# Storage of the first down-projection weight operands across the up/down boundary, and the layout order of the down-phase pool

A Trainium2 kernel in Tile, reviewed for correctness before it was run.

## The reference

~~~python
import math
import jax, jax.numpy as jnp
from jax import lax
import numpy as np
D_MODEL = 1024
BATCH = 1
SEQ = 1024
DEPTH = 1
NSA_HEADS = 8
NSA_KV_HEADS = 2
NSA_GROUP = NSA_HEADS // NSA_KV_HEADS
HEAD_DIM = 64
CMP_BLOCK = 32
CMP_STRIDE = 16
CMP_HIDDEN = 256
SEL_BLOCK = 64
SEL_TOPK = 8
WINDOW = 256
WIN_QBLOCK = 128
FORCE_SCORE = 1.0e4
RET_HEADS = 4
RET_QK_DIM = 64
RET_V_DIM = 128
RET_CHUNK = 128
D_FF = 4 * D_MODEL
ROPE_THETA = 10000.0
EPS = 1e-6
NEG_INF = -1.0e30
NSA_Q_DIM = NSA_HEADS * HEAD_DIM
NSA_KV_DIM = NSA_KV_HEADS * HEAD_DIM
NSA_GATE_DIM = 3 * NSA_HEADS
RET_QK_WIDTH = RET_HEADS * RET_QK_DIM
RET_V_WIDTH = RET_HEADS * RET_V_DIM
MIX_WIDTH = NSA_Q_DIM + RET_V_WIDTH
IN_SIZES = [NSA_Q_DIM, NSA_KV_DIM, NSA_KV_DIM, NSA_KV_DIM, NSA_KV_DIM, NSA_KV_DIM, NSA_KV_DIM,
            NSA_GATE_DIM, RET_QK_WIDTH, RET_QK_WIDTH, RET_V_WIDTH, RET_V_WIDTH]
IN_WIDTH = sum(IN_SIZES)
kernel_name = "hybrid_nsa_retention_sqrelu"
def rms_norm(x, w):
    xf = x.astype(jnp.float32)
    y = xf * lax.rsqrt(jnp.mean(xf * xf, axis=-1, keepdims=True) + EPS)
    return (y * w.astype(jnp.float32)).astype(x.dtype)
def rope(x, pos):
    half = x.shape[-1] // 2
    inv = ROPE_THETA ** (-jnp.arange(half, dtype=jnp.float32) / half)
    ang = pos.astype(jnp.float32)[:, None] * inv[None, :]
    cos, sin = jnp.cos(ang), jnp.sin(ang)
    xf = x.astype(jnp.float32)
    x1, x2 = xf[..., :half], xf[..., half:]
    return jnp.concatenate([x1 * cos - x2 * sin, x2 * cos + x1 * sin], axis=-1).astype(x.dtype)
def masked_softmax(s, mask):
    s = jnp.where(mask, s.astype(jnp.float32), NEG_INF)
    p = jax.nn.softmax(s, axis=-1)
    return jnp.where(mask, p, 0.0)
def compress(blocks, w1, w2):
    b, g, n, l, d = blocks.shape
    return jax.nn.silu(blocks.reshape(b, g, n, l * d) @ w1) @ w2
def nsa_mixer(q, kc, vc, ks, vs, kw, vw, gates, q_norm_w, k_norm_w,
              cmp_pe_k, cmp_pe_v, cmp_wk1, cmp_wk2, cmp_wv1, cmp_wv2):
    B, S, _ = q.shape
    G, R, dh = NSA_KV_HEADS, NSA_GROUP, HEAD_DIM
    pos = jnp.arange(S)
    scale = dh ** -0.5
    q = q.reshape(B, S, G, R, dh).transpose(0, 2, 3, 1, 4)
    q = rope(rms_norm(q, q_norm_w), pos)
    def prep_k(k, w):
        k = k.reshape(B, S, G, dh).transpose(0, 2, 1, 3)
        return rope(rms_norm(k, w), pos)
    def prep_v(v):
        return v.reshape(B, S, G, dh).transpose(0, 2, 1, 3)
    kc, ks, kw = prep_k(kc, k_norm_w[0]), prep_k(ks, k_norm_w[1]), prep_k(kw, k_norm_w[2])
    vc, vs, vw = prep_v(vc), prep_v(vs), prep_v(vw)
    n_cmp = (S - CMP_BLOCK) // CMP_STRIDE + 1
    c_start = jnp.arange(n_cmp) * CMP_STRIDE
    cidx = c_start[:, None] + jnp.arange(CMP_BLOCK)[None, :]
    k_cmp = compress(kc[:, :, cidx] + cmp_pe_k, cmp_wk1, cmp_wk2)
    v_cmp = compress(vc[:, :, cidx] + cmp_pe_v, cmp_wv1, cmp_wv2)
    s_cmp = jnp.einsum('bgrqd,bgcd->bgrqc', q, k_cmp) * scale
    cmask = (c_start + CMP_BLOCK - 1)[None, :] <= pos[:, None]
    p_cmp = masked_softmax(s_cmp, cmask)
    o_cmp = jnp.einsum('bgrqc,bgcd->bgrqd', p_cmp.astype(v_cmp.dtype), v_cmp)
    n_blk = S // SEL_BLOCK
    jb = jnp.arange(n_blk)
    overlap = ((c_start[:, None] < (jb[None, :] + 1) * SEL_BLOCK)
               & (c_start[:, None] + CMP_BLOCK > jb[None, :] * SEL_BLOCK)).astype(jnp.float32)
    p_slc = jnp.einsum('bgrqc,cj->bgqj', p_cmp, overlap)
    cur = pos // SEL_BLOCK
    forced = (jb[None, :] == 0) | (jb[None, :] == cur[:, None]) | (jb[None, :] == cur[:, None] - 1)
    valid = jb[None, :] <= cur[:, None]
    score = jnp.where(forced, FORCE_SCORE, jnp.where(valid, p_slc, -1.0))
    n_sel = min(SEL_TOPK, n_blk)
    _, sel_idx = lax.top_k(score, n_sel)
    k_blocks = ks.reshape(B, G, n_blk, SEL_BLOCK, dh)
    v_blocks = vs.reshape(B, G, n_blk, SEL_BLOCK, dh)
    nq = S // SEL_BLOCK
    q_b = jnp.moveaxis(q.reshape(B, G, R, nq, SEL_BLOCK, dh), 3, 0)
    idx_b = jnp.moveaxis(sel_idx.reshape(B, G, nq, SEL_BLOCK, n_sel), 2, 0)
    t_b = pos.reshape(nq, SEL_BLOCK)
    bi = jnp.arange(B)[:, None, None, None]
    gi = jnp.arange(G)[None, :, None, None]
    n_keys = n_sel * SEL_BLOCK
    def sel_block(args):
        qc, ic, tc = args
        ksel = k_blocks[bi, gi, ic]
        vsel = v_blocks[bi, gi, ic]
        s = jnp.einsum('bgrqd,bgqnkd->bgrqnk', qc, ksel) * scale
        kpos = ic[..., None] * SEL_BLOCK + jnp.arange(SEL_BLOCK)
        mask = (kpos <= tc[None, None, :, None, None])[:, :, None]
        p = masked_softmax(s.reshape(B, G, R, SEL_BLOCK, n_keys),
                           mask.reshape(B, G, 1, SEL_BLOCK, n_keys))
        return jnp.einsum('bgrqk,bgqkd->bgrqd', p.astype(vsel.dtype),
                          vsel.reshape(B, G, SEL_BLOCK, n_keys, dh))
    o_sel = lax.map(sel_block, (q_b, idx_b, t_b))
    o_sel = jnp.moveaxis(o_sel, 0, 3).reshape(B, G, R, S, dh)
    nw = S // WIN_QBLOCK
    n_wk = WIN_QBLOCK + WINDOW
    widx = jnp.arange(nw)[:, None] * WIN_QBLOCK + jnp.arange(n_wk)[None, :]
    pad = ((0, 0), (0, 0), (WINDOW, 0), (0, 0))
    kwin = jnp.pad(kw, pad)[:, :, widx]
    vwin = jnp.pad(vw, pad)[:, :, widx]
    kpos = widx - WINDOW
    qw = q.reshape(B, G, R, nw, WIN_QBLOCK, dh)
    s_w = jnp.einsum('bgrcqd,bgckd->bgrcqk', qw, kwin) * scale
    tq = pos.reshape(nw, WIN_QBLOCK)
    diff = tq[:, :, None] - kpos[:, None, :]
    wmask = (diff >= 0) & (diff < WINDOW) & (kpos[:, None, :] >= 0)
    p_w = masked_softmax(s_w, wmask)
    o_win = jnp.einsum('bgrcqk,bgckd->bgrcqd', p_w.astype(vwin.dtype), vwin).reshape(B, G, R, S, dh)
    g = jax.nn.sigmoid(gates.astype(jnp.float32)).reshape(B, S, 3, G, R)
    g = g.transpose(2, 0, 3, 4, 1)[..., None].astype(q.dtype)
    o = g[0] * o_cmp + g[1] * o_sel + g[2] * o_win
    return o.transpose(0, 3, 1, 2, 4).reshape(B, S, NSA_Q_DIM)
def retention_mixer(q, k, v, gate, ret_norm_w):
    B, S, _ = q.shape
    H, dk, dv, C = RET_HEADS, RET_QK_DIM, RET_V_DIM, RET_CHUNK
    out_dtype = q.dtype
    pos = jnp.arange(S)
    q = rope(q.reshape(B, S, H, dk).transpose(0, 2, 1, 3), pos).astype(jnp.float32)
    k = (rope(k.reshape(B, S, H, dk).transpose(0, 2, 1, 3), pos).astype(jnp.float32)) * (dk ** -0.5)
    v = v.reshape(B, S, H, dv).transpose(0, 2, 1, 3).astype(jnp.float32)
    log_gamma = jnp.log(1.0 - 2.0 ** (-5.0 - jnp.arange(H, dtype=jnp.float32)))
    i = jnp.arange(C)
    d_int = i[:, None] - i[None, :]
    dmat = jnp.where(d_int >= 0,
                     jnp.exp(log_gamma[:, None, None] * jnp.maximum(d_int, 0).astype(jnp.float32)), 0.0)
    xi = jnp.exp(log_gamma[:, None] * (i + 1).astype(jnp.float32))[..., None]
    zeta = jnp.exp(log_gamma[:, None] * (C - 1 - i).astype(jnp.float32))[..., None]
    gamma_c = jnp.exp(log_gamma * C)[:, None, None]
    nc = S // C
    to_chunks = lambda t: jnp.moveaxis(t.reshape(B, H, nc, C, t.shape[-1]), 2, 0)
    def step(state, inp):
        qc, kc, vc = inp
        inner = jnp.einsum('bhqd,bhkd->bhqk', qc, kc) * dmat
        y = (jnp.einsum('bhqk,bhkv->bhqv', inner, vc)
             + jnp.einsum('bhqd,bhdv->bhqv', qc, state) * xi)
        state = gamma_c * state + jnp.einsum('bhkd,bhkv->bhdv', kc * zeta, vc)
        return state, y
    state0 = jnp.zeros((B, H, dk, dv), jnp.float32)
    _, y = lax.scan(step, state0, (to_chunks(q), to_chunks(k), to_chunks(v)))
    y = jnp.moveaxis(y, 0, 2).reshape(B, H, S, dv)
    mu = jnp.mean(y, axis=-1, keepdims=True)
    var = jnp.mean(jnp.square(y - mu), axis=-1, keepdims=True)
    y = (y - mu) * lax.rsqrt(var + EPS) * ret_norm_w.astype(jnp.float32)[None, :, None, :]
    y = y.transpose(0, 2, 1, 3).reshape(B, S, RET_V_WIDTH)
    return (jax.nn.silu(gate.astype(jnp.float32)) * y).astype(out_dtype)
def setup_inputs(seed: int = 0) -> dict:
    key = jax.random.key(seed)
    ks = jax.random.split(key, 16)
    nrm = lambda k, shape, s: jax.random.normal(k, shape, jnp.float32) * s
    L = DEPTH
    return {
        "x": nrm(ks[0], (BATCH, SEQ, D_MODEL), 1.0),
        "ln1_w": 1.0 + nrm(ks[1], (L, D_MODEL), 0.02),
        "w_in": nrm(ks[2], (L, D_MODEL, IN_WIDTH), D_MODEL ** -0.5),
        "q_norm_w": 1.0 + nrm(ks[3], (L, HEAD_DIM), 0.02),
        "k_norm_w": 1.0 + nrm(ks[4], (L, 3, HEAD_DIM), 0.02),
        "cmp_pe_k": nrm(ks[5], (L, CMP_BLOCK, HEAD_DIM), 0.02),
        "cmp_pe_v": nrm(ks[6], (L, CMP_BLOCK, HEAD_DIM), 0.02),
        "cmp_wk1": nrm(ks[7], (L, CMP_BLOCK * HEAD_DIM, CMP_HIDDEN), (CMP_BLOCK * HEAD_DIM) ** -0.5),
        "cmp_wk2": nrm(ks[8], (L, CMP_HIDDEN, HEAD_DIM), CMP_HIDDEN ** -0.5),
        "cmp_wv1": nrm(ks[9], (L, CMP_BLOCK * HEAD_DIM, CMP_HIDDEN), (CMP_BLOCK * HEAD_DIM) ** -0.5),
        "cmp_wv2": nrm(ks[10], (L, CMP_HIDDEN, HEAD_DIM), CMP_HIDDEN ** -0.5),
        "ret_norm_w": 1.0 + nrm(ks[11], (L, RET_HEADS, RET_V_DIM), 0.02),
        "w_out": nrm(ks[12], (L, MIX_WIDTH, D_MODEL), MIX_WIDTH ** -0.5),
        "ln2_w": 1.0 + nrm(ks[13], (L, D_MODEL), 0.02),
        "w_up": nrm(ks[14], (L, D_MODEL, D_FF), D_MODEL ** -0.5),
        "w_down": nrm(ks[15], (L, D_FF, D_MODEL), D_FF ** -0.5),
    }
def reference(x, ln1_w, w_in, q_norm_w, k_norm_w, cmp_pe_k, cmp_pe_v, cmp_wk1, cmp_wk2,
              cmp_wv1, cmp_wv2, ret_norm_w, w_out, ln2_w, w_up, w_down):
    split_points = [int(p) for p in np.cumsum(IN_SIZES)[:-1]]
    h = x
    for l in range(DEPTH):
        xn = rms_norm(h, ln1_w[l])
        proj = xn @ w_in[l]
        (nq_, nkc, nvc, nks, nvs, nkw, nvw, ngate,
         rq, rk, rv, rg) = jnp.split(proj, split_points, axis=-1)
        o_nsa = nsa_mixer(nq_, nkc, nvc, nks, nvs, nkw, nvw, ngate, q_norm_w[l], k_norm_w[l],
                          cmp_pe_k[l], cmp_pe_v[l], cmp_wk1[l], cmp_wk2[l], cmp_wv1[l], cmp_wv2[l])
        o_ret = retention_mixer(rq, rk, rv, rg, ret_norm_w[l])
        mix = jnp.concatenate([o_nsa, o_ret], axis=-1)
        h = h + mix @ w_out[l]
        hn = rms_norm(h, ln2_w[l])
        h = h + jnp.square(jax.nn.relu(hn @ w_up[l])) @ w_down[l]
    return h
_drawn_inputs = setup_inputs
def setup_inputs(seed=0):
    import zlib
    import numpy as np
    out = dict(_drawn_inputs(seed))
    spreads = {}
    factors = {'ln1_w': 2.973,
     'q_norm_w': 8.0,
     'k_norm_w': 8.0,
     'cmp_pe_k': 26.662,
     'cmp_pe_v': 64.0,
     'ret_norm_w': 6.565,
     'ln2_w': 9.545}
    for name, (base, spread) in spreads.items():
        noise = np.random.default_rng([zlib.crc32(name.encode()), seed]).standard_normal(out[name].shape)
        drawn = base * np.exp(spread * noise) if base else spread * noise
        out[name] = __import__('jax').numpy.asarray(drawn.astype(out[name].dtype))
    for name, factor in factors.items():
        out[name] = (out[name] * factor).astype(out[name].dtype)
    return out
~~~

## The kernel before

This version passed the check below.

Parts that the change does not touch are left out, as marked.

~~~python
import itertools
import math
from contextlib import ExitStack, nullcontext
import numpy as np
import concourse.bass as bass
import concourse.tile as tile
from concourse import mybir
from concourse._compat import with_exitstack
F32 = mybir.dt.float32
F32R = mybir.dt.float32r
I32 = mybir.dt.int32
AF = mybir.ActivationFunctionType
ALU = mybir.AluOpType
AX = mybir.AxisListType
PSUM = bass.MemoryType.PSUM
DRAM = bass.MemoryType.DRAM
S = 1024
D = 1024
NK = 8
NH = 8
NT = 8
FF = 4096
EPS = 1e-6
BIG = 1.0e30
WBUF, RBUF, XBUF, VBUF, PBUF, TBUF = 6, 2, 6, 2, 5, 4
SB, WOR, RL, RT = 3, 2, 5, 3
CR, RR, RR2, RATE = 0.5, 0.7, 1.0, [0.85, 0.6, 0.45, 0.4, 0.5, 0.6, 0.55, 0.4, 1.0]
BANKS = {"A1": [0, 1, 2, 3, 4], "M1": [5, 6], "C1": [7], "S2": [5, 6, 7], "T2": [0, 1, 2], "O2": [3], "A2": [4],
         "S3": [5, 6], "M3": [0, 1, 2], "A3": [4, 7, 3], "A4": [4, 7, 3, 5, 6, 2], "R4": [0, 1], "UX": [0, 1, 2], "UY": [3, 4, 7], "UZ": [5, 6], "DX": [2, 0, 1], "DY": [3, 4], "DZ": [5, 6, 7]}
PIECES = ["C", "KW", "Q0", "Q1", "RQ", "RK", "RVA", "RVB", "RG0", "RG1"]
TAB = {"C": 0, "KW": 1, "Q0": 1, "Q1": 1, "RQ": 2, "RK": 3}
WCOL = {"C": 16, "KW": 18, "Q0": 20, "Q1": 20}
RETW = 22
NVEC = 26
# ... lines 35 to 75 left out
def hybrid_layer(ctx, tc, xT, x, wfm, wv, vecs, pe, w1, w2, w_out, w_up, w_down,
                 ident_d, bones_d, tabs, cmask_d, cau_d, win_d, tri_d, rowm_d, selc_d, out):
    nc = tc.nc
    dram = ctx.enter_context(tc.tile_pool(name="dram", bufs=1, space=DRAM))
    top = ctx.enter_context(tc.tile_pool(name="top", bufs=1))
    cst = ctx.enter_context(tc.tile_pool(name="cst", side="right", bufs=1))
# ... lines 82 to 84 left out
    banks = ctx.enter_context(tc.tile_pool(name="banks", reuse_waits="tile", bufs=1, space=PSUM))
    class Ring:
# ... lines 87 to 90 left out
        def tile(self, shape, dtype, name, tag=None):
            return banks.tile(shape, dtype, name=name, tag=f"bank{next(self.banks)}")
    def const(name, src, shape, pool):
        t = pool.tile(shape, F32, name=name)
        nc.gpsimd.dma_start(t, src)
        return t
    vec = top.tile([128, NVEC], F32, name="vec")
    nc.sync.dma_start(vec, vecs)
    ones = top.tile([128, 128], F32, name="ones")
    nc.vector.memset(ones, 1.0)
    dC = dram.tile([128, 2, 2, S + 64], F32R, name="dC")
    dK = dram.tile([128, 2, 2, S], F32R, name="dK")
    dQ = [dram.tile([128, 2, 2, S], F32R, name=f"dQ{g}") for g in range(2)]
    dRQ = dram.tile([128, 2, 2, S], F32R, name="dRQ")
    dRK = dram.tile([128, 2, 2, S], F32R, name="dRK")
    dRV = [dram.tile([NT, 128, 2, 2, 128], F32R, name=f"dRV{j}") for j in range(2)]
    dRG = [dram.tile([NT, 128, 2, 128], F32, name=f"dRG{j}") for j in range(2)]
    dV = dram.tile([NT, 128, 4, 2, 64], F32R, name="dV")
    dH = [dram.tile([128, S], F32, name=f"dH{o}") for o in range(NK)]
    dU = [[dram.tile([128, 2, 512], F32R, name=f"dU{p}{n}") for n in range(7)] for p in range(16)]
    dMix = [dram.tile([128, 2, S], F32R, name=f"dMix{j}") for j in range(4)]
    r1 = cst.tile([128, NT + 56], F32, name="r1")[:, :NT]
    r1sq = cst.tile([128, NT], F32, name="r1sq")
    nr1 = cst.tile([128, NT], F32, name="nr1")
    r1sq64 = cst.tile([128, NT], F32, name="r1sq64")
    gates = cst.tile([128, NT, 24], F32, name="gates")
    kcy = cst.tile([128, 2, 2, 64], F32R, name="kcy")
    vcs = [cst.tile([128, 2, 2, 64], F32R, name=f"vcs{g}") for g in range(2)]
# ... lines 119 to 128 left out
    def rsqrt(pool, v, shape, tag):
        y = pool.tile(shape, F32, name=tag + "_y", tag=tag + "_y")
        a = pool.tile(shape, F32, name=tag + "_a", tag=tag + "_a")
# ... lines 132 to 138 left out
    xp = st.enter_context(tc.tile_pool(name="xp", reuse_waits="tile", bufs=1))
    wp = st.enter_context(tc.tile_pool(name="wp", reuse_waits="tile", bufs=WBUF))
    stage = ExitStack()
    sb = stage.enter_context(tc.tile_pool(name="sb", reuse_waits="tile", bufs=2))
    xhi = [xp.tile([128, S], F32R, name=f"xhi{k}") for k in range(NK)]
    xlo = [xp.tile([128, S], F32R, name=f"xlo{k}") for k in range(NK)]
# ... lines 145 to 151 left out
    def load_chunk(name, c):
# ... lines 153 to 155 left out
        raw = wp.tile([128, 560], F32, name=f"wr_{name}{c}", tag="wraw", bufs=RBUF)
        hi = wp.tile([128, 560], F32R, name=f"wh_{name}{c}", tag="whi")
        lo = wp.tile([128, 560], F32R, name=f"wl_{name}{c}", tag="wlo")
# ... lines 159 to 162 left out
    def prep_x(k):
        raw = xr.tile([128, S], F32, name=f"xraw{k}", tag="raw")
# ... lines 165 to 171 left out
    def add_squares(k, raw, acc):
        sq = acc if k == 0 else xr.tile([128, S], F32, name=f"xsq{k}", tag="xsq", bufs=2)
# ... lines 174 to 176 left out
    def stats(acc):
        ssum = pms.tile([128, NT], F32, name="ssum", tag="pt")
# ... lines 179 to 192 left out
    def load_tables(name):
        if name in TAB:
            for half in range(2):
                if (TAB[name], half) not in tables:
                    tab = tables[TAB[name], half] = sb.tile([128, 2, 512], F32, name=f"tab_{name}{half}", tag="tab")
                    nc.sync.dma_start(tab, tabs[TAB[name], half])
    def drain_rope(name, half, pA, pB):
# ... lines 200 to 203 left out
        t1 = sb.tile([128, 512], F32, name=f"t1_{name}{half}", tag="t1")
        t2 = sb.tile([128, 512], F32, name=f"t2_{name}{half}", tag="t2", bufs=1)
        t3 = sb.tile([128, 512], F32, name=f"t3_{name}{half}", tag="t3")
        t4 = sb.tile([128, 512], F32, name=f"t4_{name}{half}", tag="t4", bufs=1)
        if name in WCOL:
            raw = sb.tile([128, 2, 512], F32, name=f"raw_{name}{half}", tag="raw")
            sq = sb.tile([128, 2, 512], F32, name=f"sq_{name}{half}", tag="sq", bufs=1)
# ... lines 211 to 213 left out
            ss = pms.tile([128, 4, 4], F32, name=f"ss_{name}{half}", tag="pt")
# ... lines 215 to 217 left out
            s = sb.tile([128, 4, 4], F32, name=f"s_{name}{half}", tag="s")
# ... lines 219 to 227 left out
            sw = sb.tile([128, 16, 32], F32, name=f"sw_{name}{half}", tag="sw", bufs=1)
            nc.vector.tensor_copy(sw, s.rearrange("p t h -> p (t h)")[:, :, None].broadcast_to([128, 16, 32]))
            bc = pms.tile([128, 512], F32, name=f"bc_{name}{half}", tag="pt")
# ... lines 231 to 245 left out
        for j, o in ((0, t1), (1, t3)):
            stg = sb.tile([128, 2, 512], F32R, name=f"stg_{name}{half}{j}", tag="stg", bufs=SB)
# ... lines 248 to 250 left out
    def fm_piece(name, pp=None):
        load_tables(name)
        pp = pp or {}
        for t in range(2):
            for h in range(2):
                if (t, h) in pp:
                    continue
                p = pp[t, h] = pacc.tile([128, 512], F32, name=f"a_{name}{t}{h}", tag="acc")
# ... lines 259 to 267 left out
    def tm_piece(name):
        n = 280 if name == "V" else 256
        for t in range(NT):
            p = pacc.tile([128, 512], F32, name=f"a_{name}{t}", tag="acc")
# ... lines 272 to 282 left out
            if name[:2] == "RG":
                g = wp.tile([128, 2, 128], F32, name=f"g{name}{t}", tag="vs", bufs=VBUF)
# ... lines 285 to 288 left out
            stg = wp.tile([128, 512], F32R, name=f"vs{name}{t}", tag="vs", bufs=VBUF)
# ... lines 290 to 309 left out
    def compress():
        for g in range(2):
            nc.vector.memset(vcs[g].bitcast(F32), 0.0)
        w2r = cp.tile([128, 2, 2, 64], F32, name="w2r", bufs=1)
        nc.sync.dma_start(w2r, w2)
        w2h = cp.tile([128, 2, 2, 2, 64], F32R, name="w2h", bufs=1)
        w2l = cp.tile([128, 2, 2, 2, 64], F32R, name="w2l", bufs=1)
# ... lines 317 to 324 left out
        for kv in range(2):
            ext = cp.tile([128, 2, 2, S + 64], F32R, name=f"ext{kv}", tag="ext", bufs=1)
            for g in range(2):
                for hl in range(2):
                    src = head(dC, 2 * kv + g, hl)
                    move(ext[0:64, hl, g], src)
                    move(ext[64:128, hl, g, 0:S + 63], src[:, :, 1:])
            hid = cp.tile([128, 2, 2, 2, 64], F32R, name=f"hid{kv}", tag="hid", bufs=1)
            for hf in range(2):
                ps = pcp.tile([128, 2, 2, 66], F32, name=f"cps{kv}{hf}", tag="pt")
                for i in range(16):
                    if i % 4 == 0:
                        raw = cp.tile([128, 4, 128], F32, name=f"w1r{kv}{hf}{i}", tag="w1r", bufs=3)
# ... lines 338 to 341 left out
                        wh = cp.tile([128, 4, 128], F32R, name=f"w1h{kv}{hf}{i}", tag="w1h", bufs=3)
                        wl = cp.tile([128, 4, 128], F32R, name=f"w1l{kv}{hf}{i}", tag="w1l", bufs=3)
# ... lines 344 to 350 left out
                lo = cp.tile([128, 2, 66], F32, name=f"clo{kv}{hf}", tag="clo")
                pre = cp.tile([128, 2, 66], F32, name=f"cpre{kv}{hf}", tag="cpre")
                nc.scalar.copy(lo, ps[:, 1])
                nc.vector.tensor_tensor(pre, ps[:, 0], lo, op=ALU.add)
                act = cp.tile([128, 2, 64], F32, name=f"cact{kv}{hf}", tag="cact")
# ... lines 356 to 359 left out
            if kv == 0:
                ps = pcp.tile([128, 2, 64], F32, name="kcps", tag="pt")
                n = 0
                for hf in range(2):
                    for w, hl in ((w2h, 0), (w2h, 1), (w2l, 0)):
                        nc.tensor.matmul(ps, w[:, 0, hf], hid[:, hf, hl], start=n == 0, stop=n == 5)
                        n += 1
                both = cp.tile([128, 2, 64], F32R, name="kcb", bufs=1)
# ... lines 368 to 372 left out
            else:
                for g in range(2):
                    ps = pcp.tile([128, 64], F32, name=f"vcps{g}", tag="pt")
                    n = 0
                    for hf in range(2):
                        for w, hl in ((w2h, 0), (w2h, 1), (w2l, 0)):
                            nc.tensor.matmul(ps[0:64], hid[:, hf, hl, g], w[:, 1, hf, 0],
                                             start=n == 0, stop=n == 5)
                            n += 1
# ... lines 382 to 385 left out
    def retention(h, hf):
        half = slice(512 * hf, 512 * hf + 512)
        ry = rp.tile([128, 512], F32R, name=f"ry{h}{hf}", tag="ry", bufs=RL)
        rq = rp.tile([128, 512], F32R, name=f"rq{h}{hf}", tag="rq", bufs=RL)
        ryp = rp.tile([128, 512], F32R, name=f"ryp{h}{hf}", tag="ryp", bufs=RL)
        rv = rp.tile([128, 4, 2, 128], F32R, name=f"rv{h}{hf}", tag="rv", bufs=RL)
        rg = rp.tile([128, 4, 128], F32, name=f"rg{h}{hf}", tag="rg", bufs=RL)
# ... lines 393 to 400 left out
        if hf == 0:
            totals[h] = rp.tile([128, 128], F32, name=f"tot{h}", bufs=1)
        total = totals[h]
        yn = rp.tile([128, 4, 128], F32, name=f"yn{h}{hf}", tag="yn")
        for i in range(2):
            c, t0 = 2 * hf + i, 256 * i
            ps = psc.tile([128, 384], F32, name=f"ri{h}{c}", tag="s")
# ... lines 408 to 412 left out
            ih = rp.tile([128, 384], F32R, name=f"ih{h}{c}", tag="ih")
            il = rp.tile([128, 384], F32R, name=f"il{h}{c}", tag="il")
# ... lines 415 to 418 left out
            if c:
                sh = rp.tile([128, 2, 128], F32R, name=f"sh{h}{c}", tag="sh")
                nc.scalar.copy(sh[:, 0], total)
                sub_lo(sh[:, 1], total, sh[:, 0], nc.gpsimd)
            if c < 3:
                kd = rp.tile([128, 2, 2, 2, 64], F32R, name=f"kd{h}{c}", tag="kd")
                pt = pms.tile([128, 2, 128], F32, name=f"kp{h}{c}", tag="pt")
# ... lines 426 to 430 left out
            yc = pacc.tile([128, 2, 2, 128], F32, name=f"py{h}{c}", tag="acc")
# ... lines 432 to 442 left out
            if c < 3:
                state = pacc.tile([128, 512], F32, name=f"st{h}{c}", tag="acc")[:, :256]
# ... lines 445 to 455 left out
        bn = rp.tile([128, 4, 6], F32, name=f"bn{h}{hf}", tag="bn")
        mv = rp.tile([128, 4, 2], F32, name=f"mv{h}{hf}", tag="mv")
        v = rp.tile([128, 4], F32, name=f"vv{h}{hf}", tag="vv")
# ... lines 459 to 465 left out
        nb = rp.tile([128, 4], F32, name=f"nb{h}{hf}", tag="nb")
# ... lines 467 to 472 left out
        pb = pms.tile([128, 512], F32, name=f"rb{h}{hf}", tag="pt")
        for t in range(4):
            nc.tensor.transpose(pb[:, 128 * t:128 * t + 128], yn[:, t], ident)
        m2 = mixr[h, hf] = (mb if hf else ma).tile([128, 2, 512], F32R, name=f"mixr{h}{hf}", tag=f"m{h}")
# ... lines 477 to 482 left out
    with ExitStack() as s1:
# ... lines 484 to 487 left out
        ps = {f: pacc.tile([128, 512], F32, name="a_%s%d%d" % f, tag="acc") for f in first}
        with tc.tile_pool(name="xr", side="right", reuse_waits="tile", bufs=XBUF) as xr:
            acc = xr.tile([128, S], F32, name="xacc", bufs=1)
# ... lines 491 to 509 left out
        pet = sb.tile([64, 2, 64], F32, name="pet", tag="t2", bufs=1)
        for kv in range(2):
            nc.sync.dma_start(pet[:, kv], pe[kv].rearrange("(j i) l -> i j l", j=2))
        peh = sb.tile([64, 2, 2, 64], F32R, name="peh", tag="t4", bufs=1)
        nc.scalar.copy(peh[:, 0], pet)
        sub_lo(peh[:, 1], pet, peh[:, 0])
        for j in range(4):
            for hl in range(2):
                move(head(dC, j, hl)[:, :, S:], peh[:, hl, j // 2], nc.gpsimd)
        with tc.tile_pool(name="cp", reuse_waits="tile", bufs=2) as cp:
            weave(chain(fm_piece("KW", {f[1:]: p for f, p in ps.items() if f[0] == "KW"}), *(piece(n) for n in ("V", "Q0"))),
                  compress(), CR)
        late, keys, vals = ExitStack(), {}, {}
        ak = late.enter_context(tc.tile_pool(name="ak", side="right", reuse_waits="tile", bufs=3))
        ae = late.enter_context(tc.tile_pool(name="ae", side="right", reuse_waits="tile", bufs=1))
        def load_k(g, half):
            out = []
            ts = slice(512 * half, 512 * half + 512)
            for br in range(2):
                y = ak.tile([128, 512], F32R, name=f"y{br}{g}{half}", tag=f"y{br}")
                yp = ak.tile([128, 512], F32R, name=f"yp{br}{g}{half}", tag=f"yp{br}")
# ... lines 531 to 534 left out
        def load_v(g, half):
            v = ae.tile([128, 4, 2, 128], F32R, name=f"v{g}{half}", tag="v", bufs=3)
# ... lines 537 to 539 left out
        def load_q(g, J):
            q = ae.tile([128, 4, 256], F32R, name=f"q{g}{J}", tag="q", bufs=2)
# ... lines 542 to 562 left out
    def attention(other):
        pcm, biases = {}, {}
        def compressed(g, J, q):
            bias = biases[g, J] = ap.tile([128, 2, 16], F32, name=f"sbias{g}{J}", tag="sbias")
            for u in range(2):
                t = 2 * J + u
                ps = psc.tile([128, 4, 2, 64], F32, name=f"sc{g}{t}", tag="s")
# ... lines 570 to 573 left out
                full = pcm[g, t] = ap.tile([128, 4, 64], F32, name=f"pcm{g}{t}", tag="pcm", bufs=4)
# ... lines 575 to 577 left out
                sm = ap.tile([128, 4, 4], F32, name=f"sm{g}{t}", tag="sm")
# ... lines 579 to 591 left out
                else:
                    nc.gpsimd.tensor_tensor(p, p, sm[:, 2, :, None].broadcast_to([128, 4, n]), op=ALU.mult)
                    yield
                    acc = ap.tile([128, 64], F32, name=f"pa{g}{t}", tag="pa", bufs=1)
                    sl = ap.tile([128, 16], F32, name=f"sl{g}{t}", tag="sl", bufs=1)
                    best = ap.tile([128, 8], F32, name=f"top{g}{t}", tag="top")
# ... lines 598 to 615 left out
        def scores(g, J, r, q, res):
            h = 4 * g + r
            ks, kw = ([keys.get((g, half), (None, None))[br] for half in range(2)] for br in range(2))
            sm = ap.tile([128, 3, 2, 2], F32, name=f"rs{J}{h}", tag="rs", bufs=4)
            mn = ap.tile([128, 2, 3], F32, name=f"mn{J}{h}", tag="mn", bufs=4)
            for u in range(2):
                t = 2 * J + u
                qt = q[:, r, u * 128:u * 128 + 128]
                buf = ap.tile([128, 1408], F32, name=f"p{J}{h}{u}", tag="p", bufs=PBUF)
                n = 128 * (t + 1)
                step = 0
                for col in range(0, n, 512):
                    w = min(512, n - col)
                    ps = psc.tile([128, 512], F32, name=f"ss{t}{h}{col}", tag="s")
# ... lines 630 to 654 left out
                ps = psc.tile([128, 512], F32, name=f"sw{t}{h}", tag="s")
# ... lines 656 to 671 left out
        def split_T(pt, w, nm):
            th = ap.tile([128, 512], F32R, name=f"th{nm}", tag="th", bufs=TBUF)
            tl = ap.tile([128, 512], F32R, name=f"tl{nm}", tag="tl", bufs=TBUF)
# ... lines 675 to 677 left out
        def cmp_T(g, J, rp_):
            pt = ppt.tile([128, 512], F32, name=f"ct{g}{J}{rp_}", tag="pt")
# ... lines 680 to 682 left out
            ch = ap.tile([128, 256], F32R, name=f"ch{g}{J}{rp_}", tag="ch", bufs=1)
            cl = ap.tile([128, 256], F32R, name=f"cl{g}{J}{rp_}", tag="cl", bufs=1)
# ... lines 685 to 688 left out
        def values(g, J, r, res):
# ... lines 690 to 707 left out
            po = pov.tile([128, 256], F32, name=f"po{J}{h}", tag="o")
# ... lines 709 to 718 left out
            for i, bank in enumerate(banks):
                pt = ppt.tile([128, 512], F32, name=f"pt{J}{h}{i}", tag="pt")
# ... lines 721 to 736 left out
        def finish(J, h, po):
            hp, e = divmod(h, 2)
            if e == 0:
                box["m"] = ap.tile([128, 256], F32, name=f"mh{J}{hp}", tag="mh", bufs=1)
                box["t"] = ap.tile([128, 256], F32, name=f"mt{J}{hp}", tag="mt", bufs=1)
# ... lines 742 to 745 left out
            if e:
                m2 = ap.tile([128, 2, 256], F32R, name=f"m2{J}{hp}", tag="m2", bufs=1)
# ... lines 748 to 773 left out
        for _ in other:
            pass
    stored, mixa, mixr, wo, hac, r2, totals = set(), {}, {}, {}, [], [], {}
    mxs = ExitStack()
    def load_wout(o, part, eng):
        raw = op.tile([128, 4, 128], F32, name=f"wor{o}{part}", tag="wor", bufs=WOR)
        nc.sync.dma_start(raw, w_out[o][:, 4 * part:4 * part + 4])
        wh = op.tile([128, 4, 128], F32R, name=f"woh{o}{part}", tag=f"woh{o}")
        wl = op.tile([128, 4, 128], F32R, name=f"wol{o}{part}", tag=f"wol{o}")
# ... lines 783 to 785 left out
    def load_mix(pool, hf):
        for k in range(4):
            m = mixa[k, hf] = pool.tile([128, 2, 512], F32R, name=f"mixa{k}{hf}", tag=f"m{k}")
# ... lines 789 to 798 left out
    def rows_a(hf):
        ts = slice(512 * hf, 512 * hf + 512)
        load_mix(mb if hf else ma, hf)
        for o in range(NK):
            p = pacc.tile([128, 512], F32, name=f"oa{o}{hf}", tag="acc")
            yield from product(p, o, 0, mixa, hf)
            nc.vector.tensor_tensor(hac[o][:, ts], p, hac[o][:, ts], op=ALU.add)
            yield
            if hf:
                load_wout(o, 1, nc.gpsimd)
            yield
    def rows_r(hf, ks=range(4), then=None, order=range(NK)):
        ts = slice(512 * hf, 512 * hf + 512)
        for o in order:
            p = pacc.tile([128, 512], F32, name=f"ob{o}{hf}{ks[0]}", tag="acc")
            yield from product(p, o, 1, mixr, hf, ks)
            nc.vector.tensor_tensor(hac[o][:, ts], p, hac[o][:, ts], op=ALU.add)
            if then:
                then(o, hf)
            yield
    def early():
        nonlocal op, ma, hs
        st.close()
        hs = ctx.enter_context(tc.tile_pool(name="hs", reuse_waits="tile", bufs=1))
        r2.append(hs.tile([128, S], F32, name="r2"))
        ma = ctx.enter_context(tc.tile_pool(name="ma", reuse_waits="tile", bufs=1))
        op = mxs.enter_context(tc.tile_pool(name="op", reuse_waits="tile", bufs=1))
        for o in range(NK):
            hac.append(hs.tile([128, S], F32, name=f"hac{o}", tag=f"hac{o}"))
            nc.sync.dma_start(hac[o], xT[o])
            load_wout(o, 0, nc.gpsimd)
            yield
        while not all((k, J) in stored for k in range(4) for J in range(2)):
            yield
        yield from rows_a(0)
    op = ma = mb = hs = None
    with ExitStack() as s1:
        ap = s1.enter_context(tc.tile_pool(name="at", side="right", reuse_waits="tile", bufs=2))
# ... lines 837 to 839 left out
        pov = Ring("O2")
        attention(chain(*(piece(n) for n in ("RVA", "RVB", "RG1")), early()))
    late.close()
    mb = mxs.enter_context(tc.tile_pool(name="mb", reuse_waits="tile", bufs=1))
    with ExitStack() as s1:
        rp = s1.enter_context(tc.tile_pool(name="rp", side="right", reuse_waits="tile", bufs=RT))
# ... lines 846 to 850 left out
    NU, NG = 16, 8
    raws = ctx.enter_context(tc.tile_pool(name="raws", side="right", reuse_waits="tile", bufs=3))
    ups = ExitStack()
    hp_ = ups.enter_context(tc.tile_pool(name="hp", side="right", reuse_waits="tile", bufs=1))
    fw = ups.enter_context(tc.tile_pool(name="fw", side="right", reuse_waits="tile", bufs=1))
    hhi = {n: [hp_.tile([128, 512], F32R, name=f"bh{n}{m}") for m in range(4)] for n in ("11", "21", "T2")}
    hlo = {"T2": [hp_.tile([128, 512], F32R, name=f"blT2{m}") for m in range(4)]}
    mas = [ma.tile([128, 2, 512], F32R, name=f"bl{k}", tag=f"m{k}") for k in range(4)]
    for i, n in enumerate(("11", "21")):
        hlo[n] = [t[:, i] for t in mas]
    def split(to, raw):
        nc.scalar.copy(to[0], raw)
        sub_lo(to[1], raw, to[0])
    def minus(out, a, b, op=ALU.subtract):
        nc.vector.tensor_tensor(out, a, b, op=op)
    def quarter(half, m, hf):
        return hac[4 * half + m][:, 512 * hf:512 * hf + 512]
    def raw_tile(nm):
        return raws.tile([128, S], F32, name=nm, tag="raw")
    def scaled(o, hf):
        ts = slice(512 * hf, 512 * hf + 512)
        nc.gpsimd.dma_start(dH[o][:, ts], hac[o][:, ts])
        nc.scalar.activation(hac[o][:, ts], hac[o][:, ts], AF.Copy, scale=vec[:, 8 + o:9 + o])
    def part(n, m):
        return hhi[n][m], hlo[n][m]
    def early_sums(m):
        t2 = fw.tile([128, 512], F32, name=f"t2{m}", tag="s", bufs=2)
# ... lines 878 to 881 left out
    def late_sums():
        for m in range(4):
            split(part("T1", m), quarter(0, m, 0))
        for m in range(4):
            minus(quarter(0, m, 1), quarter(1, m, 1), quarter(0, m, 1))
# ... lines 887 to 891 left out
    stages = [itertools.cycle(range(2, 8)), itertools.cycle(range(4, 8))]
    spots = itertools.cycle([("raws", "raw")] * 3 + [("ma", f"m{k}") for k in range(4)] + [("fd", f"u{k}") for k in range(11)])
    places = {"raws": raws, "ma": ma}
    def spot(name, shape=(128, 2, 512), dtype=F32R):
        pool, tag = next(spots)
        return places[pool].tile(list(shape), dtype, name=name, tag=tag)
    def operand(p, n):
        i = next(slots[max(0, p - NU + 3)])
        pool, tag = (hs, f"hac{i}") if i < 8 else (fw, f"wo{i}")
        t = pool.tile([128, 2, 512], F32R, name=f"w{n}_{p}", tag=tag)
        return t[:, 0], t[:, 1]
# ... lines 903 to 917 left out
    def sums_up(p):
        a1, a2, b1, b2 = blocks(p)
        s1 = fw.tile([128, 512], F32, name=f"s{p}", tag="s", bufs=2)
# ... lines 921 to 930 left out
    def up(p):
# ... lines 932 to 940 left out
        def temp(nm):
            return fp.tile([128, 512], F32, name=f"{nm}{p}", tag="tmp", bufs=11)
# ... lines 943 to 945 left out
        def keep(n, t):
# ... lines 947 to 950 left out
            to = hs.tile([128, 2, 512], F32R, name=f"k{n}_{p}", tag=f"hac{next(stages[p >= NU - 3])}")
            split((to[:, 0], to[:, 1]), t)
            move(dU[p][n], to, nc.gpsimd)
        def sums(u11, u12, u22):
            minus(u11, u12, u11)
# ... lines 956 to 964 left out
        if p == 0:
            us = []
            for hf, pair in ((0, ("11", "21")), (1, ("12", "22"))):
                for i, ring in enumerate((px, py_)):
                    ps = ring.tile([128, 512], F32, name=f"pp{hf}{i}")
# ... lines 970 to 979 left out
        x = px.tile([128, 512], F32, name=f"px{p}")
        z = pz.tile([128, 512], F32, name=f"pz{p}")
        product(x, "11", "11", True)
        nc.scalar.copy(z, x)
        product(z, "12", "21", False)
        u11 = temp("u11")
        relu2(u11, z)
        keep(0, u11)
        yield
        y = py_.tile([128, 512], F32, name=f"py{p}")
        product(x, "S2", "T2", False)
        u12 = temp("u12")
        nc.scalar.copy(u12, x)
        product(y, "S1", "T1", True)
        u22 = temp("u22")
        nc.scalar.copy(u22, y)
        yield
        product(x, "S3", "T3", False)
        nc.vector.tensor_tensor(u22, x, u22, op=ALU.add)
        relu2(u22, u22)
        keep(5, u22)
        product(y, "S4", "22", False)
        nc.vector.tensor_tensor(u12, y, u12, op=ALU.add)
        relu2(u12, u12)
        sums(u11, u12, u22)
        yield
        product(x, "22", "T4", False)
        u21 = temp("u21")
        relu2(u21, x)
        last(u21, u22)
        yield
    hr = ups.enter_context(tc.tile_pool(name="hr", side="right", reuse_waits="tile", bufs=1))
    def both(pool, n, tag):
        hhi[n] = [pool.tile([128, 512], F32R, name=f"bh{n}{m}", tag=f"h{tag}{m}") for m in range(4)]
        hlo[n] = [pool.tile([128, 512], F32R, name=f"bl{n}{m}", tag=f"l{tag}{m}") for m in range(4)]
    for n in ("12", "22"):
        both(hr, n, n)
    fetch_up(0)
    for o in range(NK):
        scaled(o, 0)
        split(part("21" if o >= 4 else "11", o % 4), quarter(o // 4, o % 4, 0))
    first_up(0)
    pacc = Ring("A4")
    def ready(o, hf):
        scaled(o, 1)
        split(part("22" if o >= 4 else "12", o % 4), quarter(o // 4, o % 4, 1))
    for _ in rows_r(1, range(1, 4), ready, (0, 4, 1, 5, 2, 6, 3, 7)):
        pass
    mxs.close()
    fp = ctx.enter_context(tc.tile_pool(name="fp", reuse_waits="tile", bufs=2))
    hq = ups.enter_context(tc.tile_pool(name="hq", side="right", reuse_waits="tile", bufs=1))
    for n in ("T1", "T4"):
        both(hq, n, n)
    def norm():
        for o in range(NK):
            h = raw_tile(f"hs{o}")
            nc.sync.dma_start(h, dH[o])
            if o == 0:
                nc.scalar.activation(r2[0], h, AF.Square)
            else:
                nc.scalar.activation(h, h, AF.Square)
                nc.vector.tensor_tensor(r2[0], r2[0], h, op=ALU.add)
            yield
        for hf in range(2):
            r = r2[0][:, 512 * hf:512 * hf + 512]
            ps = pz.tile([128, 512], F32, name=f"pr{hf}")
            nc.tensor.matmul(ps, ones, r, start=True, stop=True)
            nc.vector.tensor_scalar(r, ps, scalar1=1.0 / D, scalar2=EPS, op0=ALU.mult, op1=ALU.add)
            yield
    plain = up(0)
    next(plain)
    fetch_up(1)
    first_up(1)
    for m in range(4):
        early_sums(m)
    both(hr, "T3", "12")
    late_sums()
    for _ in plain:
        pass
    pairs = [(0, NU - 1)] + [(2 * g - 1, 2 * g) for g in range(1, NG)]
    def load_w(g, c, parts, q=nc.gpsimd):
        cols = slice(256 * c, 256 * c + 256)
        for k, p in enumerate(pairs[g]):
            for i, to in enumerate(parts):
                q.dma_start(to(k), w_down[2 * p + i].rearrange("p (h n) -> p h n", h=2)[:, :, cols])
    def sums_w(b):
        minus(b[3], b[4], b[6], ALU.add)
        minus(b[2], b[3], b[0])
        minus(b[4], b[0], b[4])
        minus(b[5], b[1], b[2])
    def by_half(t):
        return t.rearrange("p (q n) -> p q n", q=2)
    def first_w():
        t = [fw.tile([128, 2, 2, 256], F32, name=f"wq0{i}", tag=f"wo{8 + i}") for i in range(4)]
        load_w(0, 0, [lambda q: t[0][:, :, q], lambda q: t[1][:, :, q]], nc.sync)
        b = {n: t[i][:, j].rearrange("p q n -> p (q n)")
             for i, ns in enumerate(((0, 4), (1, 6), (3, 2), (5,))) for j, n in enumerate(ns)}
        yield
        def put(n, i=None):
            if i is None:
                w0[n] = [fp.tile([128, 512], F32R, name=f"w0{n}{j}", tag="tmp", bufs=11) for j in range(2)]
            else:
                to = hs.tile([128, 2, 512], F32R, name=f"w0{n}", tag=f"hac{i}")
                w0[n] = [to[:, 0], to[:, 1]]
            split(w0[n], b[n])
        sums_w(b)
        for n in (0, 3, 5):
            put(n)
        yield
        put(2, 6)
        put(1, 2)
        yield
        put(4, 7)
        put(6, 3)
        yield
        yield
    sums, w0 = norm(), {}
    for p in range(1, NU):
        fetch_up(p + 1)
        ahead = first_w() if p == NU - 1 else itertools.repeat(None)
        next(ahead)
        sums_up(p)
        for _ in up(p):
            next(ahead)
        first_up(p + 1)
        if p >= 4:
            next(sums, None)
    ups.close()
    with ExitStack() as s1:
        fd = s1.enter_context(tc.tile_pool(name="fd", reuse_waits="tile", bufs=1))
        dx, dy, dz = Ring("DX"), Ring("DY"), Ring("DZ")
        def wide(n, g, c, dtype=F32R):
            return fd.tile([128, 7, 2, 256], dtype, name=f"{n}_{g}{c}", tag=n if n == "wq" else f"{n}{c}")
        parts_w = {(g, c): [wide(n, g, c) for n in ("wh", "wl")] for g, c in ((1, 0), (0, 1))}
        raw_w = {(0, 1): wide("wq", 0, 1, F32)}
        places["fd"] = fd
        early = {k: fd.tile([128, 2, 512], F32R, name=f"u{'0' if k < 7 else '1'}{k}", tag=f"u{k}")
                 for k in (10, 9, 8, 7, 0, 1, 2, 3, 4, 5, 6)}
        for _ in range(11):
            next(spots)
        early = [early[k] for k in range(11)]
        def later_w(g, c):
            wq = raw_w.pop((g, c), None) or wide("wq", g, c, F32)
            wh, wl = parts_w.pop((g, c), None) or [wide(n, g, c) for n in ("wh", "wl")]
            load_w(g, c, [lambda q: wq[:, 0:5:4, q], lambda q: wq[:, 1:7:5, q]])
            sums_w({n: wq[:, n] for n in range(7)})
            for part in (slice(0, 3), slice(3, 7)):
                split((wh[:, part], wl[:, part]), wq[:, part])
            return {n: (wh[:, n], wl[:, n]) for n in range(7)}
        def load_u(g, order):
            ops = {}
            for n in order:
                for q, p in enumerate(pairs[g]):
                    if (g, q) == (0, 1):
                        ops[n, q] = kept[n]
                        continue
                    ops[n, q] = early.pop(0) if early else spot(f"u{g}{n}{q}")
                    move(ops[n, q], dU[p][n])
            return ops
        def down(ps, ws, us, n, j, first):
            cs = slice(128 * j, 128 * j + 128)
            wh, wl = ws[n]
            for q in range(2):
                u = us[n, q]
                nc.tensor.matmul(ps, wh[:, q, cs], u[:, 0], start=first and q == 0, stop=False, skip_group_check=not first)
                nc.tensor.matmul(ps, wl[:, q, cs], u[:, 0], start=False, stop=False, skip_group_check=not first)
                nc.tensor.matmul(ps, wh[:, q, cs], u[:, 1], start=False, stop=q == 1, skip_group_check=not first)
        def add(g, ps, o, hf, first, last):
            ts = slice(512 * hf, 512 * hf + 512)
            y = ys[o][:, ts]
            if g == 0 and first:
                nc.scalar.copy(y, ps)
                return
            nc.vector.tensor_tensor(y, ps, y, op=ALU.add)
            if g == NG - 1 and last:
                nc.vector.tensor_tensor(y, y, r2[0][:, ts], op=ALU.mult)
                nc.sync.dma_start(out[o][:, ts], y)
        def residual(h, o, hf):
            ts = slice(512 * hf, 512 * hf + 512)
            minus(h[:, ts], h[:, ts], r2[0][:, ts], ALU.mult)
            minus(ys[o][:, ts], ys[o][:, ts], h[:, ts], ALU.add)
        ORDER = (0, 1, 2, 3, 4, 5, 6)
        ws = {n: [by_half(t) for t in w0[n]] for n in range(7)}
        us = load_u(0, (0, 3, 5, 2, 4, 1, 6))
        ys = [hs.tile([128, S], F32, name=f"y{o}", tag=f"hac{o}") for o in (0, 1, 4, 5, 2, 3, 6, 7)]
        ys = [ys[i] for i in (0, 1, 4, 5, 2, 3, 6, 7)]
        for g in range(NG):
            for c in range(2):
                nxt = later_w(g + c, 1 - c) if g + c < NG else None
                if c and g + 1 < NG:
                    nus = load_u(g + 1, ORDER)
                o = 2 * (g - 2) + c
                h = None
                if 0 <= o < NK:
                    h = spot(f"h{o}", (128, S), F32)
                    nc.sync.dma_start(h, dH[o])
                x, y, z = ([r.tile([128, 512], F32, name=f"{n}{g}{c}{j}") for j in range(2)]
                           for n, r in (("dx", dx), ("dy", dy), ("dz", dz)))
                for n in ORDER if g or c else (0, 3, 5, 2, 4, 1, 6):
                    ps = y if n in (3, 5) else z if n == 1 else x
                    for j in range(2):
                        down(ps[j], ws, us, n, j, n in (0, 3))
                        if n == 0:
                            nc.scalar.copy(z[j], x[j])
                        else:
                            k = 2 * c + j
                            to, hf, where = {1: (k, 0, "fl"), 2: (k, 1, "f"), 3: (k + 4, 1, "f"), 4: (k + 4, 1, "l"),
                                             5: (k, 1, "l"), 6: (k + 4, 0, "fl")}[n]
                            add(g, ps[j], to, hf, ("f" in where) if (g or c) else n in (1, 3, 5, 6), "l" in where)
                    if h is not None and n in (3, 5):
                        residual(h, o, n == 5)
                    if g == NG - 2 and n in (4, 6):
                        r = r2[0][:, 512 * c + 256 * (n == 6):][:, :256]
                        nc.vector.reciprocal(r, r)
                ws = nxt
            us = nus
_NAMES = ["xT", "x", "wfm", "wv", "vecs", "pe", "w1", "w2", "w_out", "w_up", "w_down",
          "ident", "bones", "tabs", "cmask", "cau", "winm", "tri", "rowm", "selc"]
def _constants():
    f = np.float32
    t = np.arange(S)
    inv = (10000.0 ** (-np.arange(32, dtype=np.float64) / 32)).astype(f)
    ang = t.astype(f)[:, None] * inv[None, :]
    cos, sin = np.cos(ang).T, np.sin(ang).T
    tabs = np.empty((4, 128, 2, S), f)
    tabs[1, :, 0], tabs[1, :, 1] = np.tile(cos, (4, 1)), np.tile(sin, (4, 1))
    tabs[0, :64] = tabs[1, :64]
    tabs[0, 64:, 0], tabs[0, 64:, 1] = 1.0, 0.0
    for h in range(4):
        lg = math.log(1.0 - 2.0 ** (-5.0 - h))
        gq, gk = np.exp(lg * (t + 1)), np.exp(-lg * (t + 1)) * 64 ** -0.5
        r = slice(32 * h, 32 * h + 32)
        tabs[2, r, 0], tabs[2, r, 1] = cos * gq, sin * gq
        tabs[3, r, 0], tabs[3, r, 1] = cos * gk, sin * gk
    tabs = tabs.reshape(4, 128, 2, 2, 512).transpose(0, 3, 1, 2, 4)
    bones = np.kron(np.eye(4), np.ones((32, 1)))
    p = np.arange(128)
    tok = (128 * np.arange(8)[None, :] + p[:, None])
# ... lines 1218 to 1234 left out
def _layout(x, ln1_w, w_in, q_norm_w, k_norm_w, cmp_pe_k, cmp_pe_v, cmp_wk1, cmp_wk2, cmp_wv1, cmp_wv2,
# ... lines 1236 to 1265 left out
    arrs = dict(
        xT=xs.T.reshape(8, 128, S), x=xs.reshape(8, 128, D), wfm=wfm, wv=wv,
        vecs=np.concatenate(vecs, 1), pe=np.tile(np.stack([a(cmp_pe_k)[0].T, a(cmp_pe_v)[0].T]), (1, 1, 2)),
# ... lines 1269 to 1271 left out
def kernel(**inputs):
# ... lines 1273 to 1277 left out
    for n in _NAMES:
        feed[f"in_{n}"] = arrs[n]
        args.append(nc.dram_tensor(f"in_{n}", arrs[n].shape, mybir.dt.from_np(arrs[n].dtype),
                                   kind="ExternalInput").ap())
    args.append(nc.dram_tensor("out_0", (8, 128, S), F32, kind="ExternalOutput").ap())
# ... lines 1283 to 1288 left out
~~~

## The change

The hi/lo splits of four of the seven first down-projection weight combinations leave the `hac` slots of `hs`. They go into the `hq` slots that held `T1`, which is dead once the last up block has run its S1·T1 product, so the `hac` slots stay free for staging and for the output tiles. In the down pool, `wq` moves behind `u10` and `u9`. The first raw weight load then lies over other retired memory, and the two late operand tiles take the place it had.

~~~diff
--- before.py
+++ after.py
@@ -1078,19 +1078,18 @@
         def put(n, i=None):
             if i is None:
                 w0[n] = [fp.tile([128, 512], F32R, name=f"w0{n}{j}", tag="tmp", bufs=11) for j in range(2)]
             else:
-                to = hs.tile([128, 2, 512], F32R, name=f"w0{n}", tag=f"hac{i}")
-                w0[n] = [to[:, 0], to[:, 1]]
+                w0[n] = [hq.tile([128, 512], F32R, name=f"w0{n}{j}", tag=f"{j}T1{i}") for j in "hl"]
             split(w0[n], b[n])
         sums_w(b)
         for n in (0, 3, 5):
             put(n)
         yield
-        put(2, 6)
-        put(1, 2)
+        put(2, 0)
+        put(1, 1)
         yield
-        put(4, 7)
+        put(4, 2)
         put(6, 3)
         yield
         yield
     sums, w0 = norm(), {}
@@ -1110,12 +1109,13 @@
         dx, dy, dz = Ring("DX"), Ring("DY"), Ring("DZ")
         def wide(n, g, c, dtype=F32R):
             return fd.tile([128, 7, 2, 256], dtype, name=f"{n}_{g}{c}", tag=n if n == "wq" else f"{n}{c}")
         parts_w = {(g, c): [wide(n, g, c) for n in ("wh", "wl")] for g, c in ((1, 0), (0, 1))}
-        raw_w = {(0, 1): wide("wq", 0, 1, F32)}
-        places["fd"] = fd
-        early = {k: fd.tile([128, 2, 512], F32R, name=f"u{'0' if k < 7 else '1'}{k}", tag=f"u{k}")
-                 for k in (10, 9, 8, 7, 0, 1, 2, 3, 4, 5, 6)}
+        places["fd"], early, raw_w = fd, {}, {}
+        for k in (10, 9, 8, 7, 0, 1, 2, 3, 4, 5, 6):
+            if k == 8:
+                raw_w[0, 1] = wide("wq", 0, 1, F32)
+            early[k] = fd.tile([128, 2, 512], F32R, name=f"u{'0' if k < 7 else '1'}{k}", tag=f"u{k}")
         for _ in range(11):
             next(spots)
         early = [early[k] for k in range(11)]
         def later_w(g, c):
~~~

## The check

The check is the build for the chip, then a run in the instruction-level simulator with its race detector on. The run must end, and the outputs must be finite and agree with the reference within bounds. The ways it can end:

A. it passes
B. a data race: two accesses to the same memory (SBUF, PSUM or DRAM) that nothing orders, a PSUM bank conflict among them
C. a semaphore race: a wait that different increments can meet, or an increment or clear that is not ordered with a wait and can change what the wait sees
D. deadlock or hang: instructions wait on each other for ever, whether the build finds the cycle, the simulator stops, or the run times out
E. NaN or inf turns up in an output or on the way
F. wrong values: finite, but they differ from the reference by more than the check allows
G. a read of memory that was never written or still holds another tile's data, or an access out of bounds
H. the build refuses the kernel: no space, an operand or instruction that the hardware rules do not allow, or a check of the builder such as low-precision accumulation
I. the chip stops the program with an error

## The review, before the run

**1. Lifetime of `w0` in `hq` (least trust).**
- `hq` is entered on `ups`, and `ups.close()` runs before `ws = {n: [by_half(t) for t in w0[n]] ...}`. The (g, c) = (0, 0) matmuls therefore read eight tiles of a closed pool. The old homes, `hs` and `fp`, are on `ctx` and outlive this point.
- Tile releases are generated after tracing and depend on all accessors of a tile. On that rule the reads after the close still hold the bytes. `fd` has `reuse_waits="tile"`, so an overlapping `fd` tile waits for those releases.
- If the builder instead forbids access after a close, or fixes the release at the close, this fails as H, G or B. No visible line of the old code reads a tile after its pool closed, so there is no precedent.

**2. What overlays those slots.**
- Left side per partition: `hs` 36,864, `ma` 16,384 and `fp` 22,528 bytes, plus `top`.
- Right side: `raws` 12,288, `hp` 32,768, `hr` 32,768 and `hq` 32,768. `fw` is at least 20,480, assuming only `wo8` to `wo11`.
- The sum is 206,848 before constants, against about 208 KiB usable (the Trainium skill, "SBUF — State Buffer"). So `hq` lies almost directly above `fp`, where `fd` begins.
- In `fd`, `wh0`, `wl0`, `wh1` and `wl1` fill 0 to 57,344 in steps of 14,336. `hq` covers roughly the first 32 KiB.
- If tags ascend, `T1` lies under `wh0`/`wl0`, the parts for (1,0). `later_w(1, 0)` writes those at g=0, c=1, after the (0,0) products in code.
- If tags descend, the top of `T1` also meets `wh1`, which `later_w(0, 1)` writes in code before the (0,0) matmuls.
- That second case is a delay, not a cycle. The (0,0) matmuls need `w0`, `us`, PSUM banks and `ys`, and none of these needs `wh1`. Ready work may pass the blocked split.

**3. Reuse of the `T1` slots.**
- Tags `f"{j}T1{i}"` with j in "hl" give `hT10` to `lT13`, exactly those made by `both(hq, "T1", "T1")`. The shape is the same [128, 512] F32R, so the pool does not grow.
- `T1`'s visible reader is `product(y, "S1", "T1", True)`, before the second yield of `up`. For p=15, `put(2, 0)` and `put(1, 1)` run after that yield; `put(4, 2)` and `put(6, 3)` run after the third.
- Each new tile waits for the matmuls that read the old one. The last products use T3, 22 and T4.

**4. Generator steps.** The yields in `first_w` are unchanged: one load step, then four `next(ahead)` calls from the four yields of `up`. All seven `w0` entries exist before the down phase.

**5. Layout of `fd`.**
- Total is 5×14,336 + 11×4,096 = 116,736 bytes, unchanged.
- `u10` and `u9` move to 57,344–65,536 and `wq` to 65,536–79,872. `u8` and later tiles keep their addresses.
- `wq` now lies mainly over `fw`, whose tiles are last read by the splits in `first_w` and by the up products. Nothing there waits on `wq`, so no cycle forms.
- `early` is still rebuilt in index order, and `spots` still advances by 11.

**6. `hac` slots.** `ys` for (0,0) are 0, 1, 4, 5; for (0,1) they are 2, 3, 6, 7. Removing `w0` from hac 2, 3, 6 and 7 removes waits only.

**7. Shapes and views.** `by_half` receives tiles, as it already did for n = 0, 3, 5. `split(w0[n], b[n])` writes both full halves, so there is no unwritten read. Names such as `w02h` do not clash with `w030`.

**8. PSUM and semaphores.** Banks, accumulation groups and matmul order are untouched. No manual semaphore is involved.

**9. Numerics.** The values and summation order are the same.

The layout work fits the closed-pool reuse: the parts for (1,0) sit first in `fd`, where a late release does least harm. Per-tile release tracking should order it.

Chances: A 0.62, B 0.05, C 0.01, D 0.08, E 0.01, F 0.03, G 0.07, H 0.12, I 0.01.

Forecast: A.

## The result

The version deadlocked.

~~~text
DeadlockException: Deadlock detected!
Tile u120_11650 (needed by I-11651, InstDMACopy from kernel.py::122) is waiting for a slot of tag 'raw' of pool 'raws' (bufs=3); all of that tag's slots are held by k0_15_11348, k3_15_11438, k5_15_11419.
Tile u131_11656 (needed by I-11657, InstDMACopy from kernel.py::122) is waiting for a slot of tag 'm0' of pool 'ma' (bufs=1); all of that tag's slots are held by k4_15_11442.
Tile u140_11658 (needed by I-11659, InstDMACopy from kernel.py::122) is waiting for a slot of tag 'm1' of pool 'ma' (bufs=1); all of that tag's slots are held by k2_15_11446.
Tile u141_11660 (needed by I-11661, InstDMACopy from kernel.py::122) is waiting for a slot of tag 'm2' of pool 'ma' (bufs=1); all of that tag's slots are held by k1_15_11472.
Tile u150_11662 (needed by I-11663, InstDMACopy from kernel.py::122) is waiting for a slot of tag 'm3' of pool 'ma' (bufs=1); all of that tag's slots are held by k6_15_11476.
If the tiles on a line above must be live at the same time, raise bufs= for their tag or give some of them another tag.
  line 1283, in kernel: with tile.TileContext(nc, schedule_with_timeline_sim=True) as tc:
~~~

## The repair

A later version passed the same check. Against the failing version:

~~~diff
--- before.py
+++ after.py
@@ -1073,28 +1073,29 @@
         t = [fw.tile([128, 2, 2, 256], F32, name=f"wq0{i}", tag=f"wo{8 + i}") for i in range(4)]
         load_w(0, 0, [lambda q: t[0][:, :, q], lambda q: t[1][:, :, q]], nc.sync)
         b = {n: t[i][:, j].rearrange("p q n -> p (q n)")
              for i, ns in enumerate(((0, 4), (1, 6), (3, 2), (5,))) for j, n in enumerate(ns)}
         yield
         def put(n, i=None):
             if i is None:
                 w0[n] = [fp.tile([128, 512], F32R, name=f"w0{n}{j}", tag="tmp", bufs=11) for j in range(2)]
             else:
-                w0[n] = [hq.tile([128, 512], F32R, name=f"w0{n}{j}", tag=f"{j}T1{i}") for j in "hl"]
+                to = hs.tile([128, 2, 512], F32R, name=f"w0{n}", tag=f"hac{i}")
+                w0[n] = [to[:, 0], to[:, 1]]
             split(w0[n], b[n])
         sums_w(b)
         for n in (0, 3, 5):
             put(n)
         yield
-        put(2, 0)
-        put(1, 1)
+        put(2)
+        put(4)
+        put(1, 2)
         yield
-        put(4, 2)
         put(6, 3)
         yield
         yield
     sums, w0 = norm(), {}
     for p in range(1, NU):
         fetch_up(p + 1)
         ahead = first_w() if p == NU - 1 else itertools.repeat(None)
         next(ahead)
         sums_up(p)
~~~

## Which parts matter

Each of these was run through the same check:

- only the part of the repair at lines 1082 to 1082 (from `w0[n] = [hq.tile([128, 512], F32R, name=f"w0{n}{j}", tag=f"{j}T1{i}") `) of the failing version: passed the check
- only the part of the repair at lines 1088 to 1091 (from `put(2, 0)`) of the failing version: deadlocked, as before

## Why

**What the message shows.** `u120`, named by `f"u{g}{n}{q}"`, is the tile for g=1, n=2, q=0.
- `load_u(0, ...)` pops seven of the eleven `early` tiles, one per n for q=0. For q=1 it takes `kept[n]`.
- `load_u(1, ORDER)` pops the last four for n=0 and n=1. It then calls `spot`: `u120`, `u121`, `u130` in `raws`, and `u131`, `u140`, `u141`, `u150` in `m0` to `m3`. These are the five printed waiters, plus two queued behind `u120`.

**Waiter and holder in code order.** The holders `k0_15` to `k6_15` are made first, in `up(15)`. The waiters follow, in `load_u(1, ORDER)` at g=0, c=1. The last readers of the holders, the (0,1) matmuls of `down`, come later still. So the group-1 loads wait for the group-0 matmuls. The passing version has that same order, so these waits are a symptom. Something kept group 0 from finishing.

**The cause.** The line is:

`w0[n] = [hq.tile([128, 512], F32R, name=f"w0{n}{j}", tag=f"{j}T1{i}") for j in "hl"]`

The order in code is:
1. `put` writes four of the seven `w0` operands into `hq` while p=15 runs.
2. `ups.close()` retires `hq`.
3. `fd` opens on the left side, over the space that the right-side pools gave up.
4. The (0,0) matmuls read `w0` in `hq` and the q=0 operands in `early`, which are `fd` tiles.

A release depends on all accessors of a tile, so `w0` in `hq` is released only after step 4. If `fd` must wait for `hq`, the cycle is closed. `early` waits for `w0` to be released, the release waits for the (0,0) matmuls, and those wait for `early`. Group 0 then stalls, the `k*_15` tiles stay held, and the group-1 loads stall as printed.

**Sign that `fd` had no memory.** The next `spot` after `u150` is `fd` tag `u0`, for `u151`. Had the early tile of that tag held its slot, `u151` should be listed, since that tile is read as long as `k0_15` is. No `fd` tag appears in the message.

**The repair.** The runs of parts decide.
- Line 1082 alone, putting `w0` back in `hs` with indices 0 to 3, passed. It is a cure: `hs` is entered on `ctx`, outlives `ups` and is not under `fd`, so on this account `fd` no longer waits for its own readers.
- Lines 1088 to 1091 alone deadlocked as before. With them n=2 and n=4 go to `fp`, but `put(1, 2)` and `put(6, 3)` still put two operands in `hq`. That is enough.
- Those lines are therefore neither needed nor sufficient. In the full repair they choose the slots and move the n=4 split one step earlier.
- The repair keeps `wq` behind `u10` and `u9`, so that reordering alone does not cause the deadlock.

**Not settled.** The runs do not show whether `fd` waits for `hq` as a whole or only where addresses overlap. On the review's layout estimate the early tiles lie beyond `hq`, which, with the missing `fd` tags, points to a wait wider than the overlapping tiles. The layout rests partly on omitted lines and the rule of `reuse_waits="tile"` is not printed, so this link is inferred.

## On a chip

No program reaches the chip, because the build itself stops with `DeadlockException`. If the same waits were emitted they could never be met, and the Trainium skill ("Debugging Trainium Hangs") gives an unsatisfiable set of waits as a cause of kernel hangs; nothing shown ran this version on a chip.

## The review in hindsight

The review put its least trust in the right place, `w0` living in a closed pool, but listed only H, G or B as ways for it to fail and gave D 0.08.

The step that stopped short was: "That second case is a delay, not a cycle. The (0,0) matmuls need `w0`, `us`, PSUM banks and `ys`, and none of these needs `wh1`." It tested only whether the path leads back to `wh1`. It named `us` and did not follow it: `ops[n, q] = early.pop(0) if early else spot(...)` makes seven of those operands `fd` tiles. The matmuls that release `hq` thus need the pool that takes over its space.

On its own premise that step holds; the premise, which no printed line proves, was that `fd` waits for `hq` only tile by tile at overlapping addresses ("Per-tile release tracking should order it"), on a layout computed with parts left out.

The code showed the risk before any run: `ups.close()` stands between `first_w` and the readers of `w0`, `fd` is opened in between, and one matmul in `down` takes its weight from `hq` and its `u` from `fd`. The old home of the four moved operands, `hs`, survives the close, as the review itself noted.

## What to carry to other kernels

When a tile moves to another pool, compare the pool's close with the tile's last reader. If the reader comes after the close, list the pools opened in between and check whether that reader also needs a tile of one of them. If it does, the old tile and the new pool may wait for each other. Where a deadlock message names slots that were held in the same order in a passing version, look for what keeps the holders' readers from running.
